# A change to a kernel

A Trainium2 kernel in raw Bass. Each change is traced through the code before it is run; then its result is given, and at the end why.

## The inputs

From the reference program:

~~~python
D_MODEL = 1024
BATCH = 1
SEQ = 256
DEPTH = 1
HEAD_DIM = 64
RWKV_HEADS = 12
RWKV_WIDTH = RWKV_HEADS * HEAD_DIM
DECAY_LORA = 64
ICLR_LORA = 64
GATE_LORA = 128
ATTN_GROUPS = ((128, 1), (512, 4), (2048, 16))
HEADS_PER_GROUP = 4
ATTN_HEADS = HEADS_PER_GROUP * len(ATTN_GROUPS)
ATTN_WIDTH = ATTN_HEADS * HEAD_DIM
ATTN_OUT_WIDTH = HEADS_PER_GROUP * HEAD_DIM
ATTN_BLOCK = 128
ROPE_THETA = 10000.0
D_FF = -(-8 * D_MODEL // (3 * 256)) * 256
SHIFT_WIDTH = 3 * RWKV_WIDTH + DECAY_LORA + ICLR_LORA + GATE_LORA
IN_WIDTH = SHIFT_WIDTH + 3 * ATTN_WIDTH + 2 * D_MODEL
NORM_EPS = 1e-6
GN_EPS = 64e-5
DEPTH_2 = 2
N_META = 16
BLOCK = 128
N_PAD = BLOCK - N_META
FOX_HEADS = 8
FOX_HEAD_DIM = D_MODEL // 16
FOX_WIDTH = FOX_HEADS * FOX_HEAD_DIM
GLA_HEADS = 4
GLA_WIDTH = D_MODEL // 2
GLA_DV = GLA_WIDTH // GLA_HEADS
GLA_DK = GLA_DV // 2
GLA_KWIDTH = GLA_HEADS * GLA_DK
GLA_GATE_RANK = 16
GLA_GATE_TEMP = 16.0
D_FF_2 = ((8 * D_MODEL // 3 + 127) // 128) * 128
def setup_inputs(seed=0):
    out = dict(first_inputs(seed))
    for name, value in second_inputs(seed + 1).items():
        if name != "x":
            out[name + "_2"] = value
    return out
def setup_inputs(seed=0):
    import zlib
    import numpy as np
    out = dict(_drawn_inputs(seed))
    spreads = {}
    factors = {'w2': 8.0,
     'lnx_b': 4.845,
     'g_gla_out_2': 11.777,
     'g_post_ffn1_2': 3.055,
     'g_pre_ffn2_2': 4.045,
     'g_post_ffn2_2': 5.836,
     'b_f_2': 46.968,
     'g_post_mix_2': 3.161}
    for name, (base, spread) in spreads.items():
        noise = np.random.default_rng([zlib.crc32(name.encode()), seed]).standard_normal(out[name].shape)
        drawn = base * np.exp(spread * noise) if base else spread * noise
        out[name] = __import__('jax').numpy.asarray(drawn.astype(out[name].dtype))
    for name, factor in factors.items():
        out[name] = (out[name] * factor).astype(out[name].dtype)
    return out
~~~

## The kernel

This version passes the check below. Parts that the changes do not touch are left out, as marked.

~~~python
from contextlib import ExitStack
import numpy as np
import concourse.bass as bass
from concourse import mybir
F32 = mybir.dt.float32
F32R = mybir.dt.float32r
ALU = mybir.AluOpType
ACT = mybir.ActivationFunctionType
AX = mybir.AxisListType.X
P = 128
D = 1024
KT = D // P
SEQ = 256
META = 16
TOK = META + SEQ
HD = 64
EPS = 1e-6
# ... lines 18 to 30 left out
GLA_C = 68
GLA_N = TOK // GLA_C
# ... lines 33 to 64 left out
    at, cols = {}, 0
# ... lines 66 to 68 left out
        at[name] = (cols, n)
# ... lines 70 to 73 left out
        at[name] = (cols, n)
# ... lines 75 to 86 left out
def constants():
    c = np.zeros((P, CONST_COLS), np.float32)
    def put(name, a):
        at, n = CONST[name]
# ... lines 91 to 103 left out
    for g, (window, dil) in enumerate(GROUPS):
        before, diag = q + P - k, q - k
# ... lines 106 to 121 left out
    g = np.arange(GLA_C)
# ... lines 123 to 125 left out
class Panel:
# ... lines 127 to 131 left out
    def ahead2(self):
        return Panel(self.half + 1, self.par)
# ... lines 134 to 148 left out
def allocate(k, nc, ctx):
    where = [16512]
    def at(name, shape, dt=F32, offset=None):
# ... lines 152 to 160 left out
    def chain(start, *items):
        out = []
        for name, shape, *dt in items:
            t, start = at(name, shape, dt[0] if dt else F32, offset=start)
            out.append(t)
        return out, start
# ... lines 167 to 173 left out
    k.root = fixed("root", [P, TOK])
    k.rstd = fixed("rstd", [P, TOK])
    norm_at = where[0]
    k.sq = fixed("sq", [P, 2, TOK])
# ... lines 178 to 185 left out
    k.eps = fixed("eps", [P, 2])
    k.warm = fixed("warm", [P, 8])
# ... lines 188 to 194 left out
    (k.a_hi, k.a_lo, k.sig, k.t_ff, k.a_ff, k.g_ff), end = chain(
# ... lines 196 to 199 left out
    (k.w3_hi, k.w3_lo), end = chain(third_at, ("w3_hi", [P, IN_K * P], F32R), ("w3_lo", [P, IN_K * P], F32R))
    assert end <= top
    k.scale = k.ssum
    (k.p_in, k.gates, k.c1), qkv_at = chain(
        arena, ("p_in", [P, SHIFT_TILES, SEQ + 1]), ("gates", [P, 16, SEQ]), ("c1", [P, RT, SEQ]))
    (k.qkv,), late = chain(qkv_at, ("qkv", [P, 18, SEQ]))
    ada_at = top - 4 * ADA_PRELOADED * ADA_K * P
    (k.ada_first,), end = chain(ada_at, ("ada_first", [P, ADA_PRELOADED, ADA_K * P]))
    k.ada_slot = k.ada_first[:, ADA_FIRST, :]
    assert h_end - 4 * KT * TOK <= ada_at and late <= ada_at + 4 * ADA_FIRST * ADA_K * P
    (k.qs, k.kz), end = chain(h_at, ("qs", [P, 3, SEQ]), ("kz", [P, 3, 2, SEQ]),)
    (k.vs, k.vz, k.s_att), end = chain(
        end, ("vs", [P, 3, SEQ]), ("vz", [P, 3, 2, 2, P]), ("s_att", [P, 2, 3, SEQ]))
    (k.rt1, k.rt2), _ = chain(norm_at, ("rt1", [P, 2, SEQ]), ("rt2", [P, 2, SEQ]))
    assert end <= h_end, (end, h_end)
    (k.p_att, k.pt_att, k.st_att), att_end = chain(
        late, ("p_att", [P, 2, 3, SEQ]), ("pt_att", [P, 2, 6, P]), ("st_att", [P, 2, 4]))
    assert att_end <= late + 4 * 2 * RT * SEQ + 96
    (k.bon, k.gate, k.tmp), end = chain(
        qkv_at, ("bon", [P, RT, SEQ]), ("gate", [P, RT, SEQ]), ("tmp", [P, RT, SEQ]))
    assert end <= late
    (k.beta, k.kap), rest = chain(late, ("beta", [P, RT, SEQ]), ("kap", [P, RT, SEQ]))
    (k.sw, k.kk, k.reset, k.w2p, k.a2p), end2 = chain(
        h_at, ("sw", [P, RT, SEQ]), ("kk", [P, RT, SEQ]), ("reset", [P, SEQ]), ("w2p", [P, RW]), ("a2p", [P, RW]))
    (k.g2,), end2 = chain(end2, ("g2", [P, RW]))
    assert end2 <= h_end
    (k.pc, k.yb_keep), rest = chain(rest, ("pc", [P, RT, NCH]), ("yb_keep", [P, 2, SEQ]))
# ... lines 227 to 232 left out
    for name, shape in names:
        (made[name],), place = chain(place, (name, shape))
    assert place <= h_end, (place, h_end)
    h_place = place
    place = rest
    for name, shape in (("qbt", st), ("qkt", st), ("au", bd), ("bet_bd", bd), ("bet_st", st), ("kat_bd", bd),
                        ("vt_bd", bd)):
        (made[name],), place = chain(place, (name, shape))
    assert place <= top, (place, top)
    place = qkv_at + 2 * 4 * RT * SEQ
    for name, shape in (("w_bd", bd), ("u_bd", bd), ("f_st", st), ("n_st", st)):
        (made[name],), place = chain(place, (name, shape))
    assert place <= late, (place, late)
    place = norm_at
    for name, shape in (("vt_st", st), ("u_st", st), ("m_bd", bd), ("s_st", [P, CHUNK]), ("s_bd", [P, 3, P])):
        (made[name],), place = chain(place, (name, shape))
# ... lines 249 to 251 left out
    for name, t in made.items():
        (second[name],), place = chain(place, (name + "_2nd", list(t.shape)))
    assert place <= 16512 + 4 * 6 * FT * P, place
    k.m = (made, second)
    (k.sel, k.per_head), end = chain(norm_end - 4 * (RT * 32 + SEQ), ("sel", [P, RT * 32]), ("per_head", [32, SEQ]))
    (k.spread,), _ = chain(h_end - 4 * RT * P, ("spread", [32, RT * P]))
    assert end2 <= h_end - 4 * RT * P and h_place <= h_end - 4 * RT * P
    (k.y1_hi, k.y1_lo), end = chain(arena, ("y1_hi", [P, KT, SEQ], F32R), ("y1_lo", [P, KT, SEQ], F32R))
    assert end <= arena + 4 * SHIFT_TILES * (SEQ + 1)
    (k.p2, k.y_hi, k.y_lo), mix_at = chain(
        arena, ("p2", [P, 40, TOK]), ("y_hi", [P, KT, TOK], F32R), ("y_lo", [P, KT, TOK], F32R))
    (k.small, k.wal, k.gcum), end = chain(mix_at, ("small", [P, TOK]), ("wal", [P, 256]), ("gcum", [P, 2, TOK]))
    (k.gst, k.cum, k.lf), end = chain(end, ("gst", [P, 2, 3, GLA_N]), ("cum", [P, TOK]), ("lf", [P, TOK]))
    (k.e1, k.e2, k.gr_), rest = chain(end, ("e1", [P, 2, TOK]), ("e2", [P, 2, TOK]), ("gr_", [P, 4, TOK]))
    (k.fvz, k.fpt, k.fstat, k.fy), rest = chain(
        rest, ("fvz", [P, 2, 3, 2, P]), ("fpt", [P, 2, 3, P]), ("fstat", [P, 2, 4]), ("fy", [P, TOK]))
    assert rest <= top, (rest, top)
    f_at = h_end - 4 * KT * TOK
    (k.fkz, k.fs, k.fp), rest = chain(
        f_at, ("fkz", [P, 2, 2, TOK]), ("fs", [P, 2, TOK]), ("fp", [P, 2, TOK]))
    assert rest <= h_end, (rest, h_end)
    (k.sel8, k.chl), rest = chain(norm_at, ("sel8", [CUM_ROWS, 8, P], F32R), ("chl", [CUM_ROWS, TOK], F32R))
    assert rest <= norm_end
    def spare(i):
        return 16512 + 4 * (i * FT * P + IN_K * P)
    spare_size = 4 * (FT - IN_K) * P
    k.g = ({}, {})
    place_f, place_norm, place_e = f_at, norm_at, end
    for s in range(2):
        g = k.g[s]
        (g["vt"],), place_f = chain(place_f, (f"gla_vt{s}", [GLA_C, GLA_N, 2, P]))
# ... lines 283 to 293 stand in the diff
    k.mb = ctx.enter_context(nc.psum_tensor("mb", [P, 4, 512], F32))
    k.stat = k.mb[:, 3, 0:TOK]
def semaphores(k, sem):
    k.landed = (sem("landed0"), sem("landed1"))
    k.ada_first_landed = [sem(f"ada_first_landed{i}") for i in range(ADA_PRELOADED)]
    k.ada_landed = [sem(f"ada_landed{i}") for i in range(ADA_MORE)]
# ... lines 300 to 313 left out
    k.sq_ready = sem("sq_ready")
# ... lines 315 to 318 left out
    k.root_ready = sem("root_ready")
# ... lines 320 to 394 left out
    k.gz_ready = sem("gz_ready")
    k.gexp_ready = sem("gexp_ready")
    k.gla_copy = sem("gla_copy")
    k.gla_tok = sem("gla_tok")
    k.gla_tok_evac = sem("gla_tok_evac")
# ... lines 400 to 406 stand in the diff
    k.gla_root = sem("gla_root")
    k.wh_y = sem("wh_y")
    k.gyh_ready = sem("gyh_ready")
    k.y_ready = sem("y_ready")
    k.settled = sem("settled")
# ... lines 412 to 425 left out
    k.meta_zero = sem("meta_zero")
# ... lines 427 to 442 left out
def const(k, name, rows=slice(0, P)):
    at, n = CONST[name]
    return k.const[rows, at:at + n]
def vec(k, name, t=0, layer=None, n=1, rows=slice(0, P)):
    at = VEC[name][0]
# ... lines 448 to 475 left out
    W = slice(META, TOK)
# ... lines 477 to 505 left out
def split_hi(k, act, p, size):
    for par in (0, 1):
        if par == p.par:
            act.wait_ge(k.landed[par], p.landed())
    act.wait_ge(k.panel_done, p.count(1))
    k.nc.scalar.activation(k.w_hi[:, p.par, 0:size * P], k.land[:, p.par, 0:size * P],
                           ACT.Copy).then_inc(k.hi_ready, 1)
# ... lines 513 to 516 left out
def split_hi_third(k, act, p, size):
    act.wait_ge(k.landed[p.par], p.landed())
    k.nc.scalar.activation(k.w3_hi[:, 0:size * P], k.land[:, p.par, 0:size * P], ACT.Copy).then_inc(k.hi_ready, 1)
# ... lines 520 to 523 left out
def ahead(fn, k, eng, p, nxt, size):
    if nxt is not None:
        fn(k, eng, p.ahead2(), size if nxt == "same" else nxt)
# ... lines 527 to 541 left out
def pe_project_z(k, pe, b, start, count, tiles, W, loop=0):
    n = W.stop - W.start
    done = 0
    def square_sum():
        nonlocal done
        pe.wait_ge(k.sq_ready, z_squares(b) + done + 1)
        moving = k.sq[:, 0, W] if done == 0 else k.f[:, done - 1, W]
        r = k.nc.tensor.matmul(k.mb[:, 2, 0:n], k.mean_ones[:, :], moving, start=done == 0, stop=done == KT)
        done += 1
# ... lines 551 to 556 stand in the diff
            last = tile_mm(k, k.acc[:, 2 * p.par + o, 0:n], p.par, o * KT + t, k.h_hi[:, t, W], k.h_lo[:, t, W],
                           t == 0, t == KT - 1)
        if t == KT - 1:
            last.then_inc(k.panel_done, 1)
        if t >= SUMS_BEHIND:
            square_sum()
    while done < KT:
        square_sum()
    square_sum().then_inc(k.z_sums, 1)
# ... lines 566 to 573 left out
def pe_project(k, pe, start, count, tiles, W, loop=0, ready=None):
# ... lines 575 to 594 left out
def dve_ada(k, dve, slot, src, sums_done):
# ... lines 596 to 598 left out
    for t in range(KT):
# ... lines 600 to 603 left out
        else:
            k.nc.vector.scalar_tensor_tensor(out, w[:, t], c, out, ALU.mult, ALU.add)
        if t % 4 == 3:
            dve.drain()
    k.nc.vector.tensor_tensor(sums, sums, more, ALU.add)
    dve.drain()
    k.nc.vector.tensor_tensor(sums[:, 0], sums[:, 0], sums[:, 1], ALU.add).then_inc(k.ada_products, 1)
# ... lines 611 to 613 left out
        last = k.nc.tensor.matmul(k.mb[:, 2, bass.ds(n * 2 + o, 1)], k.sq_post[:, 2 * slot, o * P:(o + 1) * P],
                                  k.mean_ones[:, 0:1], start=True, stop=True)
# ... lines 616 to 624 left out
def dve_mod(k, dve, first, n):
    k.nc.vector.scalar_tensor_tensor(k.mod[:, first:first + n], k.mb[:, 2, first:first + n], float(D),
                                     vec(k, "b_ada", first, n=n), ALU.mult, ALU.add)
# ... lines 628 to 650 left out
def pe_down(k, pe, start, W, first, loop=0):
# ... lines 652 to 656 left out
        last = tile_mm(k, k.acc[:, 2 * p.par, 0:n], p.par, t, k.a_hi[:, t, W], k.a_lo[:, t, W],
                       t == 0, t == FT - 1)
# ... lines 659 to 666 left out
def pe_branches(k, pe, start, W, y_hi, y_lo, first, loop=0, ready=None):
# ... lines 668 to 691 left out
def act_root(k, W):
    k.nc.scalar.activation(k.root[:, W], k.mb[:, 3, 0:W.stop - W.start], ACT.Sqrt,
                           bias=k.eps[:, 0:1]).then_inc(k.root_ready, 1)
def dve_rstd(k, dve, n, W):
    dve.wait_ge(k.root_ready, n + 1)
    k.nc.vector.reciprocal(k.rstd[:, W], k.root[:, W])
    dve.drain()
def act_pre_sums(k, act, i, W, updates=None):
    for t in range(KT):
# ... lines 701 to 703 left out
        k.nc.scalar.activation(k.sq[:, t % 2, W], k.x[:, t, W], ACT.Square).then_inc(k.sq_ready, 1)
    act.wait_ge(k.sq_used, i * KT + (KT + 2))
    act_root(k, W)
def act_pre(k, act, i, W, shift=None, updates=None):
    act_pre_sums(k, act, i, W, updates)
    act_pre_split(k, act, i, W, shift)
def act_pre_split(k, act, i, W, shift=None):
    for t in range(KT):
        act.wait_ge(k.n_ready, i * KT + (t + 1))
        if shift is None:
            r = k.nc.scalar.activation(k.h_hi[:, t, W], k.f[:, t, W], ACT.Copy)
# ... lines 715 to 717 left out
def dve_pre(k, dve, i, W, gain, shift=None):
    dve_rstd(k, dve, i * 2, W)
    dve_pre_apply(k, dve, i, W, gain, shift)
def dve_pre_apply(k, dve, i, W, gain, shift=None):
# ... lines 722 to 726 left out
    for t in range(KT):
# ... lines 728 to 735 left out
        else:
            r = v.scalar_tensor_tensor(k.h_lo[:, t, W], k.f[:, t, W], shift(t), hh, ALU.add, ALU.subtract)
        r.then_inc(k.hl_ready, 1)
def pe_pre(k, pe, i, W):
    for t in range(KT):
        pe.wait_ge(k.sq_ready, i * KT + (t + 1))
        k.nc.tensor.matmul(k.mb[:, 3, 0:W.stop - W.start], k.mean_ones[:, :], k.sq[:, t % 2, W],
                           start=t == 0, stop=t == KT - 1).then_inc(k.sq_used, 1)
def act_products(k, act, i, start, tiles, W, size, nxt, loop=0):
    n = W.stop - W.start
    def one(t, p, ahead_size):
        act.wait_ge(k.panel_done, p.count(3))
        for o in range(tiles):
            k.nc.scalar.activation(k.sq_post[:, 2 * p.par + o, W], k.acc[:, 2 * p.par + o, 0:n],
                                   ACT.Square).then_inc(k.sq_post_ready, 1)
        ahead(split_hi, k, act, p, ahead_size, size)
    section(act, start, KT // tiles, one, loop, nxt)
def dve_products(k, dve, i, start, tiles, W, size, nxt, loop=0):
    n = W.stop - W.start
    v = k.nc.vector
    def one(idx, p, ahead_size):
        dve.wait_ge(k.panel_done, p.count(3))
        for o in range(tiles):
# ... lines 759 to 762 left out
            r = v.tensor_tensor(k.ssum[:, W], k.ssum[:, W], k.sq_post[:, 2 * p.par + o, W], ALU.add)
# ... lines 764 to 768 left out
def dve_post(k, dve, i, W, gain, late=None, loop=0):
# ... lines 770 to 772 left out
    for t in range(0, KT, 2):
# ... lines 774 to 776 left out
        for u in (t, t + 1):
            v.tensor_tensor(k.x[:, u, W], k.x[:, u, W], k.f[:, u, W], ALU.add).then_inc(k.x_ready, 1)
# ... lines 779 to 784 left out
def pe_stat_z(k, pe, b, start, tiles, W, loop=0):
    stat = k.mb[:, 3, 0:W.stop - W.start]
    last = Panel.of(start + KT // tiles - 1, loop)
# ... lines 788 to 794 left out
def act_products_z(k, act, b, start, tiles, W, size, nxt, loop=0):
    n = W.stop - W.start
    count = KT // tiles
    def one(t, p, ahead_size):
        act.wait_ge(k.panel_done, p.count(3))
# ... lines 800 to 811 stand in the diff
    count = KT // tiles
    v = k.nc.vector
    v.memset(k.ssum[:, :], 0.0)
    dve.drain()
    def one(idx, p, ahead_size):
        dve.wait_ge(k.panel_done, p.count(3))
        for o in range(tiles):
# ... lines 819 to 823 left out
            if idx < count - 1:
                v.tensor_tensor(k.ssum[:, W], k.ssum[:, W], k.sq_post[:, 2 * p.par + o, W], ALU.add)
            dve.drain()
        if ahead_size == "same":
            split_lo(k, dve, p.ahead2(), size)
        elif ahead_size == "next":
            v.drain().then_inc(k.sums_ready, 1)
# ... lines 831 to 848 stand in the diff
    act.wait_ge(k.z_sums, b)
    a(k.scale[:, W], k.mb[:, 2, 0:W.stop - W.start], ACT.Sqrt).then_inc(k.scale_root, 1)
def dve_z(k, dve, b, W, gain, start, size, loop=0):
    v = k.nc.vector
    def u(g):
        s = slice(*g)
        v.tensor_tensor(k.x[:, s, W], k.x[:, s, W], over(k.root[:, W], g[1] - g[0]), ALU.mult)
    def z(g):
        s = slice(*g)
        v.tensor_tensor(k.x[:, s, W], k.x[:, s, W], k.f[:, s, W], ALU.add).then_inc(k.z_ready, g[1] - g[0])
    def rest(t):
        dve.wait_ge(k.hh_ready, (b + 1) * KT + (t + 1))
        v.scalar_tensor_tensor(k.h_lo[:, t, W], k.x[:, t, W], gain(t), k.h_hi[:, t, W].bitcast(F32), ALU.mult,
                               ALU.subtract).then_inc(k.hl_ready, 1)
    dve.wait_ge(k.root_ready, b + 3)
    if b == 1:
        dve.wait_ge(k.meta_zero, 1)
    u(Z_GROUPS[0])
    dve.drain()
    z(Z_GROUPS[0])
# ... lines 869 to 889 stand in the diff
    dve.wait_ge(k.scale_root, b)
    k.nc.vector.reciprocal(k.scale[:, W], k.scale[:, W])
    dve.drain()
def dve_undo_root(k, W, half):
    n = (W.stop - W.start) // 2
    c = slice(W.start + half * n, W.start + (half + 1) * n)
    k.nc.vector.reciprocal(k.rstd[:, c], k.root[:, c])
def dve_undo(k, W, t):
    k.nc.vector.tensor_tensor(k.x[:, t, W], k.x[:, t, W], k.rstd[:, W], ALU.mult)
def act_gate_up_z(k, act, i, start, W, nxt, loop=0):
    z = i - 1
    a = k.nc.scalar.activation
    def rounded(t):
        act.wait_ge(k.a_ready, z * FT + (t + 1))
        a(k.a_hi[:, t, W], k.a_ff[:, t % 2, W], ACT.Copy).then_inc(k.ah_ready, 1)
    def sigmoid(t):
        act.wait_ge(k.t1_ready, z * FT + (t + 1))
        a(k.sig[:, t % 2, W], k.t_ff[:, t % 2, W], ACT.Sigmoid).then_inc(k.sig_ready, 1)
    for t in range(GU):
# ... lines 909 to 917 stand in the diff
        sigmoid(t)
        if t > 0:
            rounded(t - 1)
def dve_gate_up_z(k, dve, b, i, start, W, nxt, loop=0):
    n = W.stop - W.start
    v = k.nc.vector
    c = k.scale[:, W]
    z = i - 1
    def scaled(t, p):
        dve.wait_ge(k.panel_done, p.count(3))
        v.tensor_tensor(k.t_ff[:, t % 2, W], k.acc[:, 2 * p.par, 0:n], c, ALU.mult).then_inc(k.t1_ready, 1)
        v.tensor_tensor(k.g_ff[:, t % 2, W], k.acc[:, 2 * p.par + 1, 0:n], c, ALU.mult).then_inc(k.acc_free, 1)
# ... lines 930 to 935 left out
    def rest(t):
        dve.wait_ge(k.ah_ready, i * FT + (t + 1))
        v.tensor_tensor(k.a_lo[:, t, W], k.a_ff[:, t % 2, W], k.a_hi[:, t, W].bitcast(F32),
                        ALU.subtract).then_inc(k.al_ready, 1)
    for t in range(GU):
        p = Panel.of(start + t, loop)
        scaled(t, p)
        if t > 0:
            product(t - 1)
        if t == GU - 1:
            dve.drain()
            rest(t - 2)
            dve.drain()
            product(t)
            rest(t - 1)
            split_lo(k, dve, p.ahead2(), nxt)
            rest(t)
            continue
        if t > 0:
            split_lo(k, dve, p.ahead2(), GU_K if t < GU - 2 else nxt)
        if t > 1:
            rest(t - 2)
# ... lines 958 to 962 left out
def act_gate_up(k, act, i, start, W, nxt, loop=0):
    n = W.stop - W.start
    def one(t, p, ahead_size):
        act.wait_ge(k.panel_done, p.count(3))
        k.nc.scalar.activation(k.sig[:, p.par, W], k.acc[:, 2 * p.par, 0:n], ACT.Sigmoid).then_inc(k.sig_ready, 1)
        ahead(split_hi, k, act, p, ahead_size, GU_K)
        act.wait_ge(k.acc_free, p.count(3))
        k.nc.scalar.activation(k.a_hi[:, bass.ds(t, 1), W].rearrange("p a n -> p (a n)"), k.a_ff[:, p.par, W],
                               ACT.Copy).then_inc(k.ah_ready, 1)
    section(act, start, GU, one, loop, nxt)
def dve_gate_up(k, dve, i, start, W, nxt, loop=0):
# ... lines 974 to 989 left out
def act_ffn(k, act, i, gu, down, post, W, nxt, loop=0):
# ... lines 991 to 999 left out
def dve_ffn(k, dve, i, gu, down, post, W, gain, nxt, loop=0):
# ... lines 1001 to 1012 left out
def pe_ffn(k, pe, i, pre, gu, down, W, nxt, loop=0):
    if i == 0:
        pe_pre(k, pe, pre, W)
        pe_project(k, pe, gu, GU, 2, W, loop, ready=(k.hl_ready, pre * KT))
# ... lines 1017 to 1023 left out
def act_ahead_only(k, act, start, count, size, nxt, loop=0):
    section(act, start, count, lambda t, p, s: ahead(split_hi, k, act, p, s, size), loop, nxt, unrolled=True)
def act_copy_out(k, act, start, count, tiles, dst, n, size, nxt, loop=0, signal=None):
    def one(i, p, ahead_size):
        ahead(split_hi, k, act, p, ahead_size, size)
        act.wait_ge(k.panel_done, p.count(3))
        k.nc.scalar.activation(dst(i), k.acc[:, 2 * p.par:2 * p.par + tiles, 0:n], ACT.Copy).then_inc(k.acc_free, 1)
# ... lines 1031 to 1033 left out
def dve_copy_out(k, dve, start, count, tiles, dst, n, size, nxt, loop=0):
    def one(i, p, ahead_size):
        dve.wait_ge(k.panel_done, p.count(3))
        k.nc.vector.tensor_tensor(dst(i), k.acc[:, 2 * p.par:2 * p.par + tiles, 0:n], over(k.scale[:, 0:n], tiles),
# ... lines 1038 to 1040 left out
    section(dve, start, count, one, loop, nxt, unrolled=True)
def dve_merge(k, dve, i, start, n, ga, gb, W, nxt, loop=0):
    v = k.nc.vector
    def one(t, p, ahead_size):
# ... lines 1045 to 1048 left out
        v.tensor_tensor(k.sq_post[:, p.par, 0:n], k.upd[:, 0, 0:n], k.upd[:, 1, 0:n],
                        ALU.add).then_inc(k.merged, 1)
# ... lines 1051 to 1058 left out
def act_merge(k, act, i, start, n, W, nxt, loop=0):
    def one(t, p, ahead_size):
        ahead(split_hi, k, act, p, ahead_size, AB_K)
        act.wait_ge(k.merged, i * KT + (t + 1))
        k.nc.scalar.activation(k.h_hi[:, bass.ds(t, 1), W].rearrange("p a n -> p (a n)"),
                               k.sq_post[:, p.par, 0:n], ACT.Copy).then_inc(k.yh_ready, 1)
# ... lines 1065 to 1069 left out
HALVES = (slice(0, HD), slice(HD, P))
def att_transposed(k, h, i, n):
    if i < 4:
        bank, at = (k.mb[:, 0, :], k.acc[:, 3, :])[h], i * P
    else:
        bank, at = k.mb[:, 3, :], (2 * h + i - 4) * P
    return bank[:, at:at + n * P]
def pool_att(k, pool):
    k.nc.gpsimd.memset(k.kz[:, :, :, :], 0.0)
    k.nc.gpsimd.memset(k.vz[:, :, :, :, :], 0.0).then_inc(k.gates_ready, 1)
    rwkv_zero(k, k.nc.gpsimd, 1, ZEROED_LATE + ZEROED_EARLY)
def pe_att(k, pe):
    nc = k.nc
    ident = const(k, "ident")
    with pe.Fori(0, 2) as hp:
# ... lines 1085 to 1100 left out
        def scores(qb):
            n = (qb + 1) * P
            for h in range(2):
                pe.wait_ge(k.masked, hp * 4 + (2 * qb + h + 1))
                for g in range(3):
                    last = nc.tensor.matmul((k.mb, k.acc)[h][:, 1 + g // 2, (g % 2) * SEQ:(g % 2) * SEQ + n],
                                            k.qs[:, g, qb * P:(qb + 1) * P], k.kz[:, g, h, 0:n],
# ... lines 1108 to 1129 left out
def act_att(k, act):
    nc = k.nc
    with act.Fori(0, 2) as hp:
        act.wait_ge(k.pv_evac, hp + 1)
        for g in range(3):
            last = nc.scalar.activation(k.vs[:, g, :], tile(k.qkv, hp + (12 + 2 * g)), ACT.Copy)
# ... lines 1136 to 1138 left out
        for h in range(2):
            src = k.mb[:, 3, :].rearrange("p (g b c) -> p (g b) c", g=2, b=2)[:, :, HALVES[h]]
            last = nc.scalar.activation(k.vz[:, 0:2, :, h, HALVES[h]].rearrange("p g b c -> p (g b) c"), src, ACT.Copy)
        last.then_inc(k.v_evac, 1)
        act.wait_ge(k.v_tok, hp * 2 + 2)
        for h in range(2):
            src = k.mb[:, 0, 0:2 * P].rearrange("p (b c) -> p b c", b=2)[:, :, HALVES[h]]
            last = nc.scalar.activation(k.vz[:, 2, :, h, HALVES[h]], src, ACT.Copy)
# ... lines 1147 to 1166 left out
def dve_att(k, dve):
# ... lines 1168 to 1170 left out
    with dve.Fori(0, 2) as hp:
# ... lines 1172 to 1185 left out
        for qb in range(2):
            n = (qb + 1) * P
            cols = slice((1 - qb) * P, 2 * P)
            for h in range(2):
# ... lines 1190 to 1194 left out
                v.scalar_tensor_tensor(k.s_att[:, h, 2, 0:n], bank[:, 2, 0:n], HD ** -0.5, mask[:, 2, cols],
                                       ALU.mult, ALU.add).then_inc(k.masked, 1)
# ... lines 1197 to 1234 left out
        last = k.nc.tensor.matmul(k.mb[:, b, :], const(k, "pair_ones"), s[:, b * 512:(b + 1) * 512],
                                  start=True, stop=True)
# ... lines 1237 to 1240 left out
        last = k.nc.tensor.matmul(k.acc[0:32, 3, 0:SEQ], k.sel[:, c * 32:(c + 1) * 32], src[:, c, :],
                                  start=c == 0, stop=c == RT - 1)
# ... lines 1243 to 1246 left out
        last = k.nc.tensor.matmul(k.acc[:, c // 2, (c % 2) * SEQ:(c % 2 + 1) * SEQ],
                                  k.spread[:, c * P:(c + 1) * P], k.per_head[:, :], start=True, stop=True)
# ... lines 1249 to 1267 left out
def act_rwkv_prep(k, act):
# ... lines 1269 to 1271 left out
        last = a(k.tmp[:, t, :], k.p_in[:, T_K + t, x], ACT.Square, scale=vec(k, "k_k", t))
# ... lines 1273 to 1277 left out
    a(k.per_head[:, :], k.acc[0:32, 3, 0:SEQ], ACT.Sqrt).then_inc(k.kk_root, 1)
    a(k.p_in[:, T_G, x], k.p_in[:, T_G, x], ACT.Sigmoid).then_inc(k.wg_ready, 1)
    for c in range(RT):
# ... lines 1281 to 1284 left out
        a(k.gate[:, c, :], k.mb[:, b + 1, 0:SEQ], ACT.Copy).then_inc(k.lora_evac, 1)
    act.wait_ge(k.c_ready, 1)
    a(k.bon[:, :, :], k.c1[:, :, :], ACT.Exp, scale=DECAY).then_inc(k.exp_ready, 1)
    a(k.tmp[:, :, :], k.c1[:, :, :], ACT.Exp, scale=-DECAY).then_inc(k.exp_ready, 1)
    a(k.sw[:, :, :], k.sw[:, :, :], ACT.Exp, scale=-DECAY).then_inc(k.exp_ready, 1)
# ... lines 1290 to 1319 left out
        last = v.scalar_tensor_tensor(k.c1[:, t, :], k.p_in[:, T_R + t, x], vec(k, "r_k", t), k.kap[:, t, :],
                                      ALU.mult, ALU.mult)
# ... lines 1322 to 1334 left out
STREAMS = (0, 1)
def nth(j, per, idx, s):
    return j * (2 * per) + (2 * idx + s + 1)
# ... lines 1338 to 1342 left out
        last = engine.memset(k.m[s][name][:, :, :], 0.0)
# ... lines 1344 to 1446 left out
def act_rwkv_pairs(k, act):
# ... lines 1448 to 1453 left out
        for h, rows in enumerate(HALVES):
            r = a(k.m[s][name][rows, :, HALVES[h]], src[rows, :, 0:half], ACT.Copy)
        return r
    def st(dst, src, scale=1.0):
        for h, rows in enumerate(HALVES):
# ... lines 1459 to 1461 left out
    with act.Fori(0, RT // 2) as j:
# ... lines 1463 to 1491 left out
        for s in STREAMS:
            pair = j * 2 + s
            act.wait_ge(k.mfn_mm, nth(j, 1, 0, s))
            for c in range(NCH - 1):
                last = a(k.m[s]["n_st"][:, c, :], banks[s][:, 2, c * half:(c + 1) * half], ACT.Copy,
                         scale=k.pc[:, bass.ds(pair, 1), c:c + 1].rearrange("p a n -> p (a n)"))
            last.then_inc(k.mfn_evac, 1)
def dve_rwkv_pairs(k, dve):
# ... lines 1500 to 1507 left out
        for h, rows in enumerate(HALVES):
# ... lines 1509 to 1513 left out
    with dve.Fori(0, RT // 2) as j:
# ... lines 1515 to 1564 left out
        for s in STREAMS:
# ... lines 1566 to 1570 left out
            tt(m["f_st"][:, :, :], blocks(s, 1, half), chunks(tile(k.p_in, pair + T_R, slice(1, SEQ + 1))),
               ALU.add).then_inc(k.chain_evac, 1)
        def state(s, c, src):
# ... lines 1574 to 1579 left out
        for c in (1, 2):
# ... lines 1581 to 1587 left out
            for s in STREAMS:
                state(s, c, k.m[s]["s_st"][:, :]).then_inc(k.chain_evac, 1)
# ... lines 1590 to 1596 left out
def act_rwkv_out(k, act):
# ... lines 1598 to 1601 left out
    a(k.per_head[:, :], k.acc[0:32, 3, 0:SEQ], ACT.Sqrt, bias=k.eps[0:32, 1:2],
      scale=1.0 / HD).then_inc(k.gn_root, 1)
    act.wait_ge(k.gn_norm, 1)
    for t in range(RT):
        last = a(k.c1[:, t, :], k.c1[:, t, :], ACT.Identity, bias=vec(k, "lnx_b", t), scale=vec(k, "lnx_w", t))
# ... lines 1607 to 1609 left out
    a(k.y1_hi[:, RT:KT, :], k.yb_keep[:, :, :], ACT.Copy).then_inc(k.gn_root, 1)
# ... lines 1611 to 1656 left out
    p, W = mixed_panel(l, r), chunk_columns(l, c)
# ... lines 1658 to 1664 left out
        last = tile_mm(k, k.acc[:, 2 + o, 0:W.stop - W.start], p.par, o * KT + t, k.h_hi[:, t, W], k.h_lo[:, t, W],
                       t == 0, t == KT - 1)
# ... lines 1667 to 1681 left out
def dve_chunk_evac(k, dve, l, c):
    r, o = divmod(c, 2)
    p, W = mixed_panel(l, r), chunk_columns(l, c)
    if o == 0:
        dve.wait_ge(k.chunk_done, l * MIXED + r + 1)
    else:
        dve.wait_ge(k.panel_done, p.count(3))
    k.nc.vector.tensor_tensor(chunk_tile(k, l, c), k.acc[:, 2 + o, 0:W.stop - W.start], k.scale[:, W],
                              ALU.mult).then_inc((k.chunk_free, k.acc_free)[o], 1)
def dve_chunk_split(k, dve, l, c):
    if c % 2 == 0 and c > 0:
        r = c // 2 + 1
        split_lo(k, dve, mixed_panel(l, r), IN_K if r < MIXED else AB_K)
# ... lines 1695 to 1699 left out
        last = k.nc.tensor.matmul(k.mb[:, t, 0:TOK], k.wal[:, t * P:(t + 1) * P], k.small[:, :], start=True, stop=True)
    last.then_inc(k.dec_mm, 1)
def act_in_early(k, act, l, start, loop):
    a = k.nc.scalar.activation
    def one(i, p, ahead_size):
        ahead(split_hi, k, act, p, ahead_size, IN_K)
# ... lines 1706 to 1711 left out
        elif i == 2:
            a(k.lf[0:8, :], k.lf[0:8, :], ACT.Exp, scale=-1.0)
            a(k.e1[:, :, :], k.e1[:, :, :], ACT.Exp, scale=-1.0)
# ... lines 1715 to 1718 left out
def act_gla_decay(k, act, l):
# ... lines 1720 to 1722 left out
    a(k.e1[:, :, :], k.e2[:, :, :], ACT.Exp, scale=s)
    a(k.gst[:, :, :, :], k.gst[:, :, :, :], ACT.Exp, scale=s)
    act.drain()
    a(k.e2[:, :, :], k.e2[:, :, :], ACT.Exp, scale=-s).then_inc(k.gexp_ready, 1)
def dve_in_early(k, dve, l, start, loop):
    v = k.nc.vector
    def one(i, p, ahead_size):
        dve.wait_ge(k.panel_done, p.count(3))
        v.tensor_tensor(k.p2[:, 2 + 2 * i:4 + 2 * i, :], k.acc[:, 2 * p.par:2 * p.par + 2, 0:TOK],
                        over(k.scale[:, :], 2), ALU.mult).then_inc(k.acc_free, 1)
# ... lines 1733 to 1740 left out
        if i == 2:
            v.tensor_scalar(k.cum[0:8, :], k.small[FF_ROWS, :], vec(k, "b_f", layer=l, rows=FF_ROWS), 0.0, ALU.add,
                            ALU.min)
            dve.wait_ge(k.dec_abs, l + 1)
            for t in range(2):
                v.tensor_scalar(k.gcum[:, t, :], k.mb[:, t, 0:TOK], vec(k, "b_alpha", t, l), 0.0, ALU.add, ALU.min)
            v.memset(k.e2[:, :, :], 1.0)
            dve.drain()
        elif i == 3:
# ... lines 1750 to 1753 left out
            v.tensor_tensor_scan(k.cum[0:8, :], k.e2[0:8, 0, :], k.lf[0:8, :], 0.0, ALU.mult, ALU.add)
# ... lines 1755 to 1757 left out
            v.memset(k.e2[:, :, 0:TOK:GLA_C], 0.0)
# ... lines 1759 to 1761 left out
        elif i == 4:
            for t in range(2):
                v.tensor_tensor_scan(k.gcum[:, t, :], k.e2[:, t, :], k.e1[:, t, :], 0.0, ALU.mult, ALU.add)
            dve.drain()
            for t in range(2):
                g = k.gcum[:, t, :].rearrange("p (n c) -> p n c", n=GLA_N)
                mid = g[:, :, GLA_C // 2:GLA_C // 2 + 1]
                v.tensor_tensor(k.e2[:, t, :].rearrange("p (n c) -> p n c", n=GLA_N), g,
                                mid.broadcast_to([P, GLA_N, GLA_C]), ALU.subtract)
                v.tensor_copy(k.gst[:, t, 0, :], mid.rearrange("p n c -> p (n c)"))
                v.tensor_copy(k.gst[:, t, 1, :], g[:, :, GLA_C - 1:GLA_C].rearrange("p n c -> p (n c)"))
                v.tensor_tensor(k.gst[:, t, 2, :], g[:, :, GLA_C - 1:GLA_C].rearrange("p n c -> p (n c)"),
# ... lines 1774 to 1785 left out
def pool_mixer(k, pool, d, l):
# ... lines 1787 to 1796 left out
    for s in STREAMS:
        g.memset(k.g[s]["kz"][:, :, :], 0.0)
        g.memset(k.g[s]["scaled"][:, :, :, :], 0.0)
    pool.drain()
    eye = const(k, "eye8", slice(0, 8)).unsqueeze(2).broadcast_to([8, 8, P])
    for rows in (CUM_HI, CUM_LO):
        g.tensor_scalar(k.sel8[rows, :, :], eye, -float(HD) ** 0.5, None, ALU.mult)
        pool.drain()
    def keys(i):
        for h, rows in enumerate(HALVES):
# ... lines 1807 to 1815 left out
    for s in STREAMS:
        for h, rows in enumerate(HALVES):
            last = g.tensor_copy(k.g[s]["kz"][rows, h, :], k.p2[rows, T_GK + s, :])
        last.then_inc(k.gla_copy, 1)
def gla_chunk(n):
    return slice(n * GLA_C, (n + 1) * GLA_C)
def gla_banks(k, stage, s):
    six = (k.mb[:, 0], k.mb[:, 1], k.mb[:, 2], k.mb[:, 3], k.acc[:, 0], k.acc[:, 1])
    places = {"tok": ((2, 0, 1), (4, 5, 3)), "att": ((2, 0), (1, 4)), "state": ((3, 5), (2, 0)),
              "o": ((0, 1), (2, 3)), "mean": ((4, 5), (0, 1))}
    return [six[i] for i in places[stage][s]]
def pe_mixer(k, pe, l):
# ... lines 1828 to 1832 left out
    def token_major(i):
        for b, (lo, hi) in enumerate(BLOCKS):
# ... lines 1835 to 1895 left out
    at = n_steps + 2
    pe.wait_ge(k.gqk_ready, l + 1)
    pe.wait_ge(k.t_ready, l * FOX_PAIRS + (FOX_PAIRS + 1))
    for s in STREAMS:
        key, *value = gla_banks(k, "tok", s)
        for n in range(GLA_N):
            nc.tensor.transpose(key[0:GLA_C, n * P:(n + 1) * P], k.p2[:, T_GK + s, gla_chunk(n)], ident)
            for h in range(2):
                last = nc.tensor.transpose(value[h][0:GLA_C, n * P:(n + 1) * P],
# ... lines 1905 to 1907 left out
    for s in STREAMS:
# ... lines 1909 to 1911 left out
        for h in range(2):
            for n in range(GLA_N):
                c = gla_chunk(n)
                last = mm(gla_banks(k, "att", s)[h][0:GLA_C, c], k.g[s]["kz"][:, h, c], k.p2[:, T_GQ + s, c],
# ... lines 1916 to 1918 left out
    for s in STREAMS:
        if s == 1:
            pe.wait_ge(k.gla_att_evac, nth(l, 1, 0, 0))
        for h in range(2):
            for n in range(GLA_N - 1):
                last = mm(gla_banks(k, "state", s)[h][:, n * P:(n + 1) * P], k.g[s]["kt"][:, n, :],
                          k.g[s]["vt"][:, n, h, :], start=True, stop=True)
        last.then_inc(k.gla_state, 1)
        pe_chunk(k, pe, l, at + 3 + s)
    pe_chunk(k, pe, l, at + 5)
# ... lines 1929 to 1935 stand in the diff
                out = gla_banks(k, "o", s)[h][:, c]
                last = mm(out, k.g[s]["vt"][:, n, h, :], k.g[s]["at"][:, n, h, :], start=True, stop=n == 0)
                if n > 0:
                    last = mm(out, k.g[s]["scaled"][:, n - 1, h, :], k.p2[:, T_GQ + s, c], start=False, stop=True)
        last.then_inc(k.gla_o, 1)
    pe_chunk(k, pe, l, at + 7)
    for s in STREAMS:
# ... lines 1943 to 1945 left out
        for h in range(2):
            last = mm(gla_banks(k, "mean", s)[h][:, 0:TOK], k.mean_ones[:, :], k.g[s]["sq"][:, h, :], start=True,
# ... lines 1948 to 1951 left out
def act_mixer(k, act, l):
# ... lines 1953 to 1955 left out
    W = mixed_columns(l)
    def values(i):
        act.wait_ge(k.fox_tok, l * FOX_PAIRS + (i + 1))
        src = k.mb[:, 3, 0:3 * P].rearrange("p (c n) -> p c n", c=3)
        for h in range(2):
            a(k.fvz[0:META, i % 2, 0, h, HALVES[h]], src[0:META, 0, HALVES[h]], ACT.Copy)
            last = a(k.fvz[:, i % 2, 1:3, h, HALVES[h]], src[:, 1:3, HALVES[h]], ACT.Copy)
# ... lines 1963 to 1973 left out
    def turned(q):
# ... lines 1975 to 1977 left out
        for h in range(2):
# ... lines 1979 to 1982 left out
            last = a(k.fpt[0:META, h, 0, 0:n], tr[0:META, 0, 0:n], ACT.Copy)
            if b > 0:
                last = a(k.fpt[:, h, 1:b + 1, 0:n], tr[:, 1:b + 1, 0:n], ACT.Copy)
            last.then_inc(k.fox_pt, 1)
    def output(i):
        act.wait_ge(k.t_ready, l * FOX_PAIRS + (i + 2))
        a(k.y_hi[:, i, W], k.fy[:, W], ACT.Copy).then_inc(k.y_ready, 1)
# ... lines 1990 to 2006 left out
    at = n_steps + 1
    act_chunk_evac(k, act, l, at)
    act.wait_ge(k.gla_tok, nth(l, 1, 0, 0))
    for dst, src in zip((k.g[0]["kt"][:, :, :], k.g[0]["vt"][:, :, 0, :], k.g[0]["vt"][:, :, 1, :]),
                        gla_banks(k, "tok", 0)):
        a(dst, src[0:GLA_C].rearrange("p (n c) -> p n c", n=GLA_N), ACT.Copy).then_inc(k.gla_tok_evac, 1)
    act_chunk_split(k, act, l, at)
    act_chunk_evac(k, act, l, at + 1)
    act.wait_ge(k.gla_tok, nth(l, 1, 0, 1))
# ... lines 2016 to 2023 stand in the diff
        if c == at + 5:
# ... lines 2025 to 2030 stand in the diff
        for h in range(2):
            last = a(k.g[s]["sq"][:, h, :], gla_banks(k, "o", s)[h][:, 0:TOK], ACT.Square)
        last.then_inc(k.gla_sq, 1)
    act_chunk_split(k, act, l, at + 7)
    act_chunk_evac(k, act, l, at + 8)
    for s in STREAMS:
        act.wait_ge(k.gla_mean, nth(l, 1, 0, s))
        for h in range(2):
            last = a(k.g[s]["sq"][:, h, :], gla_banks(k, "mean", s)[h][:, 0:TOK], ACT.Sqrt, bias=k.eps[:, 0:1],
                     scale=float(D) / P)
        last.then_inc(k.gla_root, 1)
    act_chunk_split(k, act, l, at + 8)
    for c in range(at + 9, CHUNKS):
        act_chunk_evac(k, act, l, c)
        if c in (at + 10, at + 11):
            s = c - (at + 10)
            act.wait_ge(k.wh_y, nth(l, 1, 0, s))
            a(k.y_hi[:, 4 + 2 * s:6 + 2 * s, :], k.g[s]["o"][:, :, :], ACT.Copy).then_inc(k.gyh_ready, 1)
        act_chunk_split(k, act, l, c)
    act_chunk_gate(k, act, l, CHUNKS - 1).then_inc(k.mix_gates, 1)
def dve_mixer(k, dve, l):
    v = k.nc.vector
    mask = const(k, "mask_fox")
    gm = const(k, "gla_mask", slice(0, GLA_C))
    steps, first = fox_steps(l)
    n_steps = len(steps)
    W = mixed_columns(l)
    def masked(q):
# ... lines 2059 to 2061 left out
        at = (TOK - P) - lo
        for h in range(2):
            dve.wait_ge(k.fox_sc, fox_nth(l, q, h))
            v.scalar_tensor_tensor(k.fs[0:n, h, 0:hi], k.mb[0:n, h, 0:hi], HD ** -0.5, mask[0:n, at:at + hi],
                                   ALU.mult, ALU.add).then_inc(k.fox_masked, 1)
# ... lines 2067 to 2087 left out
    for q in range(n_steps + 1):
        dve_chunk_evac(k, dve, l, q)
# ... lines 2090 to 2097 left out
        dve_chunk_split(k, dve, l, q)
    dve_gla_scale(k, dve, l)
    at = n_steps + 1
    dve_chunk_evac(k, dve, l, at)
    output_lo(FOX_PAIRS - 1)
    dve_chunk_split(k, dve, l, at)
    dve_chunk_evac(k, dve, l, at + 1)
    dve.wait_ge(k.gla_tok, nth(l, 1, 0, 1))
    for h in range(2):
        v.tensor_copy(k.g[1]["vt"][:, :, h, :], gla_banks(k, "tok", 1)[1 + h][0:GLA_C].rearrange(
            "p (n c) -> p n c", n=GLA_N)).then_inc(k.gla_value_evac, 1)
    dve_chunk_split(k, dve, l, at + 1)
    dve_chunk_evac(k, dve, l, at + 2)
    for s in STREAMS:
        dve.wait_ge(k.gla_att, nth(l, 1, 0, s))
        for h in range(2):
            last = v.tensor_tensor(k.g[s]["at"][:, :, h, :],
                                   gla_banks(k, "att", s)[h][0:GLA_C, 0:TOK].rearrange("p (n c) -> p n c", n=GLA_N),
                                   over(gm, GLA_N), ALU.mult)
        last.then_inc(k.gla_att_evac, 1)
    dve_chunk_split(k, dve, l, at + 2)
    dve_chunk_evac(k, dve, l, at + 3)
    dve_chunk_split(k, dve, l, at + 3)
# ... lines 2121 to 2152 stand in the diff
        for h in range(2):
            last = v.tensor_copy(k.g[s]["o"][:, h, :], gla_banks(k, "o", s)[h][:, 0:TOK])
        last.then_inc(k.gla_copied, 1)
    dve_chunk_split(k, dve, l, at + 7)
    for c in range(at + 8, at + 10):
        s = c - (at + 8)
        dve_chunk_evac(k, dve, l, c)
        dve_chunk_split(k, dve, l, c)
        sq, o = k.g[s]["sq"], k.g[s]["o"]
        dve.wait_ge(k.gla_root, nth(l, 1, 0, s))
        v.reciprocal(sq[:, :, :], sq[:, :, :])
        dve.drain()
        for h in range(2):
            v.scalar_tensor_tensor(o[:, h, :], o[:, h, :], vec(k, "g_gla", 2 * s + h, l), sq[:, h, :], ALU.mult,
# ... lines 2167 to 2169 left out
    for c in range(at + 10, CHUNKS):
        dve_chunk_evac(k, dve, l, c)
# ... lines 2172 to 2176 left out
        dve_chunk_split(k, dve, l, c)
    dve_chunk_split(k, dve, l, CHUNKS)
# ... lines 2179 to 2206 left out
        W = mixed_columns(l)
# ... lines 2208 to 2222 left out
def program_scalar(k, act, d):
# ... lines 2224 to 2229 left out
    prologue(split_hi, k, act, 0, IN_K)
# ... lines 2231 to 2253 left out
        W = mixed_columns(l)
# ... lines 2255 to 2268 left out
def program_vector(k, dve):
# ... lines 2270 to 2296 left out
    v.scalar_tensor_tensor(k.fold[:, 0, :], k.mod[:, 8:16], 1.0, vec(k, "g_pre_mix", n=KT), ALU.add, ALU.mult)
# ... lines 2298 to 2304 left out
    v.scalar_tensor_tensor(k.fold[:, 2, :], k.mod[:, 32:40], 1.0, vec(k, "g_pre_ffn", n=KT), ALU.add, ALU.mult)
# ... lines 2306 to 2320 left out
        W = mixed_columns(l)
# ... lines 2322 to 2339 left out
def program_gpsimd(k, pool, d):
    g = k.nc.gpsimd
    g.memset(k.mean_ones[:, :], 1.0 / D)
    g.memset(k.eps[:, 0:1], EPS)
    g.memset(k.eps[:, 1:2], GN_EPS).then_inc(k.const_ready, 1)
# ... lines 2345 to 2358 left out
    g.memset(k.root[:, 0:META], 1.0)
    g.memset(k.f[:, :, 0:META], 0.0)
    pool.drain().then_inc(k.meta_zero, 1)
# ... lines 2362 to 2385 left out
def panels(w, per):
    kt, nt = w.shape[0] // P, w.shape[1] // P
    return w.reshape(kt, P, nt // per, per, P).transpose(2, 1, 3, 0, 4).reshape(nt // per, P, per * kt * P)
# ... lines 2389 to 2392 left out
def lay_out(x):
# ... lines 2394 to 2399 left out
        at, n = VEC[name]
# ... lines 2401 to 2426 left out
    heads = (c[:, None] // HD == np.arange(32)[None, :]).astype(np.float32)
# ... lines 2428 to 2433 left out
        return np.concatenate([fn(l) for l in range(LAYERS)], 0)
# ... lines 2435 to 2438 left out
        fq, fk, fv, ff, gq, gk, gv, ga, gr, ma, mb = (w[:, e - s:e] for s, e in zip(sizes, ends))
# ... lines 2440 to 2461 left out
~~~

## The check

Each version is built for the chip and then run in the instruction-level simulator with its race detector on. The run must end, and the outputs must be finite and agree with the reference within bounds. A version can fail by a data race, a semaphore race, a deadlock, NaN or inf, wrong values, a read of memory that it has not written, or a refusal by the build. The simulator fills memory that was never written with NaN and refuses most reads of bytes that still belong to an earlier tile. The race detector takes semaphore waits and drains, with what follows from them, as order. Queue order serves between TensorE's matmuls and transposes, except in the row-tile case below; on another engine it does not order a compute instruction's write after an earlier compute instruction's read, whatever the distance. It also counts as data races, when nothing orders them, two engines on one PSUM bank and 32-partition quadrant, reads included; two matmuls from different row tiles of one tiling mode into one bank and quadrant; and two Pool instructions in which different Q7 cores both read or both write the same 16 partitions, the cores being counted from each operand's start partition. A wait on an engine's compute instruction covers its earlier compute instructions. Most reads of SBUF or PSUM bytes last written under another tensor's name are refused, padding included.

## Change 1, to the kernel above

~~~diff
--- before.py
+++ after.py
@@ -283,11 +283,12 @@
         (g["at"], g["o"]), place_norm = chain(
             place_norm, (f"gla_at{s}", [GLA_C, GLA_N, 2, GLA_C]), (f"gla_o{s}", [P, 2, TOK]))
         (g["sq"],), place_e = chain(place_e, (f"gla_sq{s}", [P, 2, TOK]))
-        (g["kz"], g["state"]), full = chain(spare(s), (f"gla_kz{s}", [P, 2, TOK]), (f"gla_state{s}", [P, P]))
+        (g["kz"], even), full = chain(spare(s), (f"gla_kz{s}", [P, 2, TOK]), (f"gla_state{s}", [P, P]))
         assert full <= spare(s) + spare_size
         (g["scaled"],), full = chain(spare(2 + s), (f"gla_scaled{s}", [P, 3, 2, P]))
         assert full <= spare(2 + s) + spare_size
-        (g["kt"],), full = chain(spare(4 + s), (f"gla_kt{s}", [GLA_C, GLA_N, P]))
+        (g["kt"], odd), full = chain(spare(4 + s), (f"gla_kt{s}", [GLA_C, GLA_N, P]), (f"gla_state_odd{s}", [P, P]))
+        g["state"] = (even, odd)
         assert full <= spare(4 + s) + spare_size
     assert place_f <= h_end and place_norm <= norm_end and place_e <= end + 4 * 4 * TOK
     k.acc = ctx.enter_context(nc.psum_tensor("acc", [P, 4, 512], F32))
@@ -400,7 +401,8 @@
     k.gla_att = sem("gla_att")
     k.gla_att_evac = sem("gla_att_evac")
     k.gla_state = sem("gla_state")
-    k.gla_state_evac = sem("gla_state_evac")
+    k.gla_update = sem("gla_update")
+    k.gla_scaled = sem("gla_scaled")
     k.gla_o = sem("gla_o")
     k.gla_sq = sem("gla_sq")
     k.gla_mean = sem("gla_mean")
@@ -551,6 +553,7 @@
         return r
     p = Panel.of(start, loop)
     panel_begin(k, pe, p)
+    square_sum()
     for t in range(KT):
         pe.wait_ge(k.hl_ready, (b + 1) * KT + (t + 1))
         for o in range(tiles):
@@ -800,12 +803,13 @@
         for o in range(tiles):
             k.nc.scalar.activation(k.sq_post[:, 2 * p.par + o, W], k.acc[:, 2 * p.par + o, 0:n],
                                    ACT.Square).then_inc(k.sq_post_ready, 1)
+        if t == 0:
+            k.nc.scalar.activation(k.warm[:, b:b + 1], k.eps[:, 0:1], ACT.Sqrt)
         if ahead_size == "same":
             split_hi(k, act, p.ahead2(), size)
         elif ahead_size == "next":
             split_hi(k, act, p.ahead2(), nxt)
             split_hi_third(k, act, Panel.of(start + count + 1, loop), nxt)
-            k.nc.scalar.activation(k.warm[:, b:b + 1], k.eps[:, 0:1], ACT.Sqrt)
     section(act, start, count, one, loop, ("next", None), unrolled=True)
 def dve_products_z(k, dve, b, start, tiles, W, size, gain, nxt, loop=0):
     n = W.stop - W.start
@@ -831,18 +835,20 @@
             split_lo(k, dve, p.ahead2(), nxt)
             split_lo_third(k, dve, Panel.of(start + count + 1, loop), nxt)
     section(dve, start, count, one, loop, ("next", None), unrolled=True)
-SUMS_BEHIND = 3
+SUMS_BEHIND = 2
 Z_GROUPS = ((0, 1), (1, 2), (2, 4), (4, 6), (6, 8))
 def act_z(k, act, b, post, W, gain, start, size, loop=0):
     a = k.nc.scalar.activation
     act.wait_ge(k.stat_done, b + 1)
     act_root(k, post)
+    if b == 1:
+        act.wait_ge(k.meta_zero, 1)
+    act.wait_ge(k.root_ready, b + 3)
+    a(k.sq[:, 0, W], k.root[:, W], ACT.Square, scale=float(np.sqrt(8 * EPS))).then_inc(k.sq_ready, 1)
     for t in range(KT):
         act.wait_ge(k.z_ready, (b - 1) * KT + (t + 1))
         a(k.h_hi[:, t, W], k.x[:, t, W], ACT.Copy, scale=gain(t)).then_inc(k.hh_ready, 1)
-        if t == 0:
-            a(k.sq[:, 0, W], k.root[:, W], ACT.Square, scale=float(np.sqrt(8 * EPS))).then_inc(k.sq_ready, 1)
-        else:
+        if t > 0:
             a(k.f[:, t - 1, W], k.x[:, t - 1, W], ACT.Square).then_inc(k.sq_ready, 1)
     a(k.f[:, KT - 1, W], k.x[:, KT - 1, W], ACT.Square).then_inc(k.sq_ready, 1)
     split_hi(k, act, Panel.of(start, loop).ahead2(), size)
@@ -869,21 +875,14 @@
     u(Z_GROUPS[1])
     dve.drain()
     z(Z_GROUPS[1])
-    u(Z_GROUPS[2])
     rest(0)
-    dve.drain()
-    z(Z_GROUPS[2])
-    rest(1)
-    u(Z_GROUPS[3])
-    rest(2)
-    dve.drain()
-    z(Z_GROUPS[3])
-    rest(3)
-    u(Z_GROUPS[4])
-    rest(4)
-    dve.drain()
-    z(Z_GROUPS[4])
-    for t in (5, 6, 7):
+    for g in (2, 3, 4):
+        u(Z_GROUPS[g])
+        for t in range(Z_GROUPS[g - 1][0], Z_GROUPS[g - 1][1]):
+            rest(t)
+        dve.drain()
+        z(Z_GROUPS[g])
+    for t in range(*Z_GROUPS[4]):
         rest(t)
     split_lo(k, dve, Panel.of(start, loop).ahead2(), size)
 def dve_scale(k, dve, b, W):
@@ -909,9 +908,9 @@
         p = Panel.of(start + t, loop)
         if t == GU - 1:
             sigmoid(t)
+            split_hi(k, act, p.ahead2(), nxt)
             rounded(t - 1)
             rounded(t)
-            split_hi(k, act, p.ahead2(), nxt)
             continue
         if t > 0:
             split_hi(k, act, p.ahead2(), GU_K if t < GU - 2 else nxt)
@@ -1929,7 +1928,7 @@
     pe_chunk(k, pe, l, at + 6)
     for s in STREAMS:
         pe.wait_ge(k.gla_att_evac, nth(l, 1, 0, s))
-        pe.wait_ge(k.gla_state_evac, l + 1)
+        pe.wait_ge(k.gla_scaled, nth(l, GLA_N - 1, GLA_N - 2, 1))
         for h in range(2):
             for n in range(GLA_N):
                 c = gla_chunk(n)
@@ -2016,8 +2015,17 @@
     a(k.g[1]["kt"][:, :, :], gla_banks(k, "tok", 1)[0][0:GLA_C].rearrange("p (n c) -> p n c", n=GLA_N),
       ACT.Copy).then_inc(k.gla_tok_evac, 1)
     act_chunk_split(k, act, l, at + 1)
+    def scaled(n):
+        for s in STREAMS:
+            act.wait_ge(k.gla_update, nth(l, GLA_N - 1, n, s))
+            for h, rows in enumerate(HALVES):
+                last = a(k.g[s]["scaled"][rows, n, h, :], k.g[s]["state"][n % 2][rows, :], ACT.Copy,
+                         scale=k.gst[rows, s, 0, n + 1:n + 2])
+            last.then_inc(k.gla_scaled, 1)
     for c in range(at + 2, at + 7):
         act_chunk_evac(k, act, l, c)
+        if c == at + 6:
+            scaled(2)
         if c == at + 4:
             act.wait_ge(k.acc_free, mixed_panel(l, 5).count(3))
             a(k.gr_[:, :, :], k.p2[:, T_GR:T_GR + 4, :], ACT.Sigmoid).then_inc(k.gr_ready, 1)
@@ -2025,6 +2033,8 @@
             for raw in range(CHUNKS - GATE_CHUNKS, n_steps + 2):
                 act_chunk_gate(k, act, l, raw)
         act_chunk_split(k, act, l, c)
+        if c in (at + 4, at + 5):
+            scaled(c - (at + 4))
     act_chunk_evac(k, act, l, at + 7)
     for s in STREAMS:
         act.wait_ge(k.gla_o, nth(l, 1, 0, s))
@@ -2121,32 +2131,32 @@
     dve_chunk_evac(k, dve, l, at + 4)
     dve.wait_ge(k.gla_state, l * 2 + 2)
     heads = [(s, h, rows) for s in STREAMS for h, rows in enumerate(HALVES)]
-    for n in range(GLA_N - 1):
+    def states(n):
+        for s in STREAMS:
+            if n == 2:
+                dve.wait_ge(k.gla_scaled, nth(l, GLA_N - 1, 0, s))
+            if n > 0:
+                v.tensor_scalar(k.g[s]["state"][n % 2][:, :], k.g[s]["state"][1 - n % 2][:, :],
+                                k.gst[:, s, 1, n:n + 1], None, ALU.mult)
+        dve.drain()
         for s, h, rows in heads:
-            state = k.g[s]["state"][rows, :]
-            if n > 0:
-                v.tensor_scalar(state, state, k.gst[rows, s, 1, n:n + 1], None, ALU.mult)
-        if n > 0:
-            dve.drain()
-        for s, h, rows in heads:
-            state = k.g[s]["state"][rows, :]
+            state = k.g[s]["state"][n % 2][rows, :]
             add = gla_banks(k, "state", s)[h][rows, n * P:(n + 1) * P]
             if n > 0:
-                v.scalar_tensor_tensor(state, add, k.gst[rows, s, 2, n:n + 1], state, ALU.mult, ALU.add)
+                r = v.scalar_tensor_tensor(state, add, k.gst[rows, s, 2, n:n + 1], state, ALU.mult, ALU.add)
             else:
-                v.tensor_scalar(state, add, k.gst[rows, s, 2, n:n + 1], None, ALU.mult)
+                r = v.tensor_scalar(state, add, k.gst[rows, s, 2, n:n + 1], None, ALU.mult)
+            if h == 1:
+                r.then_inc(k.gla_update, 1)
         dve.drain()
-        for s, h, rows in heads:
-            last = v.tensor_scalar(k.g[s]["scaled"][rows, n, h, :], k.g[s]["state"][rows, :],
-                                   k.gst[rows, s, 0, n + 1:n + 2], None, ALU.mult)
-    last.then_inc(k.gla_state_evac, 1)
-    dve_chunk_split(k, dve, l, at + 4)
+    states(0)
+    dve_chunk_split(k, dve, l, at + 5)
+    states(1)
     dve_chunk_evac(k, dve, l, at + 5)
+    states(2)
+    dve_chunk_evac(k, dve, l, at + 6)
     dve.wait_ge(k.gr_ready, l + 1)
     v.tensor_tensor(k.gr_[:, :, :], k.gr_[:, :, :], k.p2[:, T_GR:T_GR + 4, :], ALU.mult)
-    dve_chunk_split(k, dve, l, at + 5)
-    dve_chunk_evac(k, dve, l, at + 6)
-    dve_chunk_split(k, dve, l, at + 6)
     dve_chunk_evac(k, dve, l, at + 7)
     for s in STREAMS:
         dve.wait_ge(k.gla_sq, nth(l, 1, 0, s))
~~~

### Trace

Step 1. The hunks in order.
- `allocate`: `g["state"]` becomes a pair. The even tile stays after `gla_kz` in `spare(s)`; `gla_state_odd` goes after `gla_kt` in `spare(4 + s)`.
- Semaphores: `gla_state_evac` goes; `gla_update` and `gla_scaled` come.
- `pe_project_z`: one `square_sum()` before the loop, on `mb` bank 2.
- `act_products_z`: the `warm` Sqrt moves to `t == 0`.
- `SUMS_BEHIND` goes from 3 to 2; `act_z` writes `k.sq[:, 0]` before the z loop, behind new waits on `meta_zero` and `root_ready`.
- `dve_z`: `u`, `rest` and `z` are reordered.
- `act_gate_up_z`: the last `split_hi` goes before the two `rounded` calls.
- `pe_mixer`: the wait becomes `gla_scaled`.
- `act_mixer`: `scaled(n)` now runs on ScalarE at `at+4`, `at+5`, `at+6`.
- `dve_mixer`: `states(0..2)` are interleaved with the chunks; splits `at+4` and `at+6` are dropped, and split `at+5` comes before evac `at+5`.

Step 2. Space. FT = 2816/128 = 22. With IN_K = 16 (two tiles of KT = 8; its line is left out), `spare_size` is 4·6·128 = 3072 bytes. `gla_kt` takes 4·4·128 = 2048, and the odd state 512 more: 2560. That fits with 512 bytes spare, and `assert full <= spare(4 + s) + spare_size` still guards it.

Step 3. First writes of the odd tile. `states(1)` writes `state[1][:, :]` on all 128 partitions, from `state[0]`, before anything reads it. `states(0)` writes `state[0][rows, :]` for both halves of each stream, so all rows are covered under that name in every layer. No NaN or foreign bytes are read here.

Step 4. `square_sum` count. The early call makes done = 1. At t = 2..7 six calls make 7, the `while` makes 8, and the last call runs with done == KT and carries `stop`. That is nine matmuls, with start only at done == 0. ScalarE's increments keep their order: sq, f0, ..., f7. The waits `z_squares(b) + done + 1` therefore match their operands.

Step 5. Can the early call hang? PE waits for the first `sq_ready`. ScalarE gives it after `stat_done`, its own `act_root`, and `meta_zero`. `act_root` raises `root_ready` to b+3, the value `dve_z` also waits for, so the added wait is met and also orders the read of `root` after its write. None of this needs the projection. The bank-2 group is alone in its bank; the projection's groups are in `acc`.

Step 6. Does `sq` now overwrite something still read? It aliases `gla_o`, `sel8` and `rt1` from `norm_at`. The readers of `gla_o` feed `y_hi`/`y_lo`, which PE consumes in the branch panels. ScalarE waits on later `panel_done` values and `stat_done` before this write, so those accesses precede it. The root columns 0..15 come from Pool's memset, and `act.wait_ge(k.meta_zero, 1)` covers b = 1.

Step 7. `dve_z` by hand. After z groups 0 and 1, z_ready is 2 and `rest(0)` needs hh 1. g=2: u(2,4), rest(1) needs z_ready 2, drain, z to 4. g=3: u(4,6), rest(2), rest(3) need 4, drain, z to 6. g=4: u(6,8), rest(4), rest(5) need 6, drain, z to 8; then rest(6), rest(7). Each rest is met by ScalarE work already released. Each `z` has a drain after its `u`, and each `rest` reads x through the `z_ready`/`hh_ready` round trip. All eight tiles appear once.

Step 8. `warm` is one write to column b, and `section(... unrolled=True)` makes `t` a Python number. In `act_gate_up_z`, `split_hi` waits for `landed` and `panel_done` of the panel that `sigmoid(t)` already followed. DVE's last trip needs `ah_ready` for t-2 (given the trip before), then `a_ready` leads to `rounded(t-1)` and `rounded(t)`; its `split_lo` comes after `rest(t-1)`. No cycle.

Step 9. Dropped splits. `dve_chunk_split` acts only for even c > 0. If `at` were even, splits `at+4` and `at+6` would be lost and PE would hang. `fox_steps` is left out, but steps run over FOX_PAIRS = 4 pairs; with 3 or 2 query blocks per pair that gives 12 or 8, so `at` = 13 or 9, odd. Then `at+4` and `at+6` are no-ops and only `at+5` counts, which is kept.

Step 10. Is split `at+5` before evac `at+5` safe? Take at = 13: c = 18, r = 10, overwriting the slot of panel 8 (chunks 16, 17). `dve_chunk_evac(at+4)` is chunk 17, o = 1, and waits on panel 8's `panel_done`. The matching ScalarE split comes after `act_chunk_evac(17)`, whose body is left out. The trailing `act_chunk_gate(k, act, l, CHUNKS - 1)` and the deferred range ending at `n_steps + 2` indicate that evac c gates chunk c-1, here 16, already evacuated. A wait there for chunk 18's evacuation would be a deadlock, but the printed lines point the other way.

Step 11. Chain between engines. DVE: evac at+4, states(0), split at+5, states(1), evac at+5, states(2), evac at+6. ScalarE: split at+4, scaled(0), evac and split at+5, scaled(1), evac at+6, scaled(2). DVE's split needs ScalarE's split at+4, which comes before scaled(0). states(2) needs scaled(0): earlier. PE's chunk at+7 = 20 uses panel 10, split before; its bank is freed by evac at+5. No cycle closes.

Step 12. Counts. nth(l,3,n,s) = 6l+2n+s+1. `gla_update` increments on h == 1 in order s0, s1; h = 0 is an earlier DVE instruction. `gla_scaled` adds two per n, and PE waits for 6l+6. Each semaphore has one producing engine.

Step 13. Hazards on the states. states(2) overwrites `state[0]`: DVE's own read in states(1) is behind a drain, and ScalarE's read in scaled(0) is behind the `n == 2` wait per stream. The in-place updates follow `dve.drain()`. State banks mb3, acc1, mb2, mb0 are rewritten by "o" only after `gla_scaled`, which follows DVE's reads through `gla_update`.

Step 14. ScalarE operands. The Trainium skill's ScalarE page allows a per-partition pointer scale, and `gst` and state start on the same partitions. `gst` was exponentiated on ScalarE with `act.drain()` after it. Pool's zeroing of `scaled` precedes through the key copies PE needs for the attention matmuls, then `gla_state` and `gla_update`; PE's own wait on `gla_copy` is in left-out lines.

Step 15. Weighing. No fault is found. The riskiest new access is the rewrite of `state[0]` in states(2), closed by `dve.wait_ge(k.gla_scaled, nth(l, GLA_N - 1, 0, s))`. What remains is a deadlock risk from the unseen `act_chunk_evac` and `fox_steps`. The forecast is that the version passes.

Verdict before the run: it passes the check (chance of passing: 83 in 100).

### Result

The version passed the check. It also gave the right result on a Trainium2 chip.

## Why change 1 passed

A near version failed with a data race:

~~~text
PsumBankConflict: PSUM bank conflict (core 0): PE WRITE(mb) and the earlier DVE READ(mb) both use PSUM bank 4, partitions 64-95, and nothing orders them: the earlier instruction is DVE instruction #1277 and engine PE is only synchronized with DVE instructions through #1275.
[cut]
~~~

From that version to this one:

~~~diff
--- before.py
+++ after.py
@@ -1929,5 +1929,5 @@
     for s in STREAMS:
         pe.wait_ge(k.gla_att_evac, nth(l, 1, 0, s))
-        pe.wait_ge(k.gla_scaled, nth(l, GLA_N - 1, GLA_N - 2, s))
+        pe.wait_ge(k.gla_scaled, nth(l, GLA_N - 1, GLA_N - 2, 1))
         for h in range(2):
             for n in range(GLA_N):
~~~

The weak place is PE's wait before the "o" matmuls. In `gla_banks`, "o" for stream 0 uses `mb` banks 0 and 1, while "state" for stream 1 uses `mb` banks 2 and 0. Stream 0's first outputs therefore overwrite a bank that DVE reads for stream 1, head 1, in `states(2)`.

`pe.wait_ge(k.gla_scaled, nth(l, GLA_N - 1, GLA_N - 2, 1))` asks for 6l+6 in both streams. ScalarE gives that increment only after `act.wait_ge(k.gla_update, ...)` for stream 1. DVE raises `gla_update` on `h == 1`, after its last read of that bank, and a wait covers the engine's earlier instructions.

The near version put `s` there, so stream 0 waited only for 6l+5 and thus, in `states(2)`, only for DVE's stream 0 updates. The message fits: `acc` is allocated before `mb`, so PSUM bank 4 is `mb` bank 0, and partitions 64-95 lie in head 1's rows. In the order of `heads`, #1275 is likely the stream 0, head 1 update and #1277 the stream 1, head 1 update.

The rule comes from the message and the check: two engines on one bank and quadrant need an order, reads included. The Trainium skill's PSUM page calls this a hardware error too. The near version on a chip: not run.

The trace in hindsight. The forecast was right. Steps 12 and 13 decided it: PE waits for 6l+6, and "o" follows DVE's reads through `gla_update`. They did not say that stream 0 needs stream 1's count, and step 15 ranked another access as riskiest.

Step 13 is false in "mb3, acc1, mb2, mb0 are rewritten by 'o'": "o" uses `mb` 0 to 3; `acc` bank 1 is next used by "mean".

Step 6 is false in "It aliases `gla_o`": `gla_at0` takes 4·2·68·4 = 2176 bytes from `norm_at`, the size of `sq`, and `gla_o0` starts behind it.

Steps 9 and 10 rested on guesses about `fox_steps` and `act_chunk_evac`, step 14 partly on left-out lines. The pass settles the deadlock doubt.

To carry over. When one semaphore counts two streams in turn and their PSUM banks are reused crosswise, list for each stream's writes which stream last read those banks, and check that the wait value covers that stream's reads.
